# A change to a kernel

A Trainium2 kernel in raw Bass. Each change is traced through the code before it is run; then its result is given, and at the end why.

## The inputs

From the reference program:

~~~python
D_MODEL = 1024
BATCH = 1
SEQ = 128
DEPTH = 2
DEC_BATCH = 1
DEC_SEQ = 512
PAST_LEN = 128
GRID_W = 64
HEAD_DIM = 64
N_HEADS_A = 8
N_KV_HEADS = 2
Q_PER_KV = N_HEADS_A // N_KV_HEADS
N_HEADS_R = 8
D_ATTN = N_HEADS_A * HEAD_DIM
D_KV = N_KV_HEADS * HEAD_DIM
D_RWKV = N_HEADS_R * HEAD_DIM
WINDOW = 128
BLOCK = 128
ROPE_BASE = 10000.0
DECAY_RANK = 64
ICLR_RANK = 64
GATE_RANK = 128
CONV_W = 3
DECAY_SCALE = 0.606531
GN_EPS = 64e-5
N_KEYS = 128
N_EXPERTS = N_KEYS * N_KEYS
PEER_HEADS = 8
PEER_TOPK = 16
D_QUERY = 256
HALF_Q = D_QUERY // 2
PEER_CHUNK = 128
N_MOD = 6
EPS = 1e-6
NEG_INF = -1e30
D_IN = D_ATTN + 2 * D_KV + 3 * D_RWKV + 2 * DECAY_RANK + 2 * ICLR_RANK + GATE_RANK
kernel_name = "hybrid_dit_swa_rwkv7_peer_step"
~~~

The reference program's inputs, by name, type and shape:

~~~text
x_prompt: float32 [1, 128, 1024]
x_sample: float32 [1, 512, 1024]
cache_k: float32 [1, 2, 128, 2, 64]
cache_v: float32 [1, 2, 128, 2, 64]
state_rwkv: float32 [1, 2, 2, 8, 64, 64]
c: float32 [1, 1024]
c_ctx: float32 [1024]
w_mod: float32 [2, 1024, 6144]
b_mod: float32 [2, 6144]
norm1: float32 [2, 1024]
norm2: float32 [2, 1024]
w_in: float32 [2, 1024, 2688]
q_norm: float32 [2, 64]
k_norm: float32 [2, 64]
sink: float32 [2, 8]
conv_rkv: float32 [2, 3, 1536]
w0: float32 [2, 2, 512]
w2: float32 [2, 2, 64, 512]
a0: float32 [2, 2, 512]
a2: float32 [2, 2, 64, 512]
g2: float32 [2, 128, 512]
k_k: float32 [2, 512]
k_a: float32 [2, 512]
r_k: float32 [2, 8, 64]
ln_x_g: float32 [2, 512]
ln_x_b: float32 [2, 512]
w_out: float32 [2, 1024, 1024]
w_query: float32 [2, 1024, 2048]
sub_keys: float32 [2, 2, 128, 128]
expert_u: float32 [2, 16384, 1024]
expert_v: float32 [2, 16384, 1024]
~~~

## The kernel

This version passes the check below. Parts that the changes do not touch are left out, as marked.

~~~python
from contextlib import ExitStack, contextmanager
import numpy as np
import concourse.bass as bass
from concourse import mybir
F32 = mybir.dt.float32
F32R = mybir.dt.float32r
BF16 = mybir.dt.bfloat16
U32 = mybir.dt.uint32
ALU = mybir.AluOpType
ACT = mybir.ActivationFunctionType
AX = mybir.AxisListType
P = 128
# ... lines 13 to 19 stand in the diff
HALF = T // 2
LAYERS = 2
HD = 64
HEADS = 8
D_R = 512
RB = D_R // P
IN_BLOCKS = 21
Q_BLOCKS = 16
OUT_BLOCKS = 8
W_BLOCKS = IN_BLOCKS + OUT_BLOCKS + Q_BLOCKS
Z_K, Z_V, Z_RKV, Z_WD, Z_AD, Z_GD = 4, 5, 6, 18, 19, 20
N_KEYS = 128
TOPK = 16
EPS = 1e-6
GN_EPS = 64e-5
DECAY = 0.606531
CHUNK = 64
CHUNKS = T // CHUNK
LEVELS = 6
N_MASKS = 5 + LEVELS
MIN_F32 = -3.0e38
FIRST_SEM = 110
SEGMENTS = ((0, 0, CTX), (1, CTX, T))
STAGES = []
_PV = [("norm1", KB), ("norm2", KB), ("q_norm", 1), ("k_norm", 1), ("conv", 36), ("a0", 8),
       ("k_k", 4), ("k_a", 4), ("r_k", 4), ("ln_g", 4), ("ln_b", 4), ("b_mod", 48), ("sink", 8), ("w0", 8)]
PV = {}
_at = 0
for _n, _w in _PV:
    PV[_n] = (_at, _at + _w)
    _at += _w
NPV = _at
@contextmanager
def stage(nc, *names):
    sems = [nc.alloc_semaphore(n, num=FIRST_SEM + i) for i, n in enumerate(names)]
    STAGES.append(names[0])
    with nc.Block(name="stage_%s_%d" % (names[0], len(STAGES)), no_gpsimd_drain=True) as block:
        yield (block, *sems)
    nc.all_engine_barrier(sems_to_clear=range(FIRST_SEM, FIRST_SEM + len(sems)))
    for sem in sems:
        nc.release_semaphore(sem)
class Names:
    pass
class Chain:
    def __init__(self, eng, sem, base=0):
        self.eng, self.sem, self.base, self.n = eng, sem, base, 0
    def __call__(self, ins):
        self.n += 1
        ins.then_inc(self.sem, 1)
        self.eng.wait_ge(self.sem, self.base + self.n)
    def mark(self, ins):
        self.n += 1
        ins.then_inc(self.sem, 1)
        return self.base + self.n
def bcast(ap, axis, n):
    ap = ap.unsqueeze(axis)
    shape = list(ap.shape)
    shape[axis] = n
    return ap.broadcast_to(shape)
def prologue(nc, s):
    CH = 4
    N = LAYERS * 48 // CH
    W = CH * P
    U = 3
    with ExitStack() as mem:
        cond = mem.enter_context(nc.sbuf_tensor("cond", [P, KB, 2], F32))
        tanh_c = mem.enter_context(nc.sbuf_tensor("tanh_c", [P, KB, 2], F32))
        w = mem.enter_context(nc.sbuf_tensor("mod_w", [P, U, KB, W], F32))
        w_hi = mem.enter_context(nc.sbuf_tensor("mod_w_hi", [P, U, KB, W], F32R))
        w_lo = mem.enter_context(nc.sbuf_tensor("mod_w_lo", [P, U, KB, W], F32R))
        rows = mem.enter_context(nc.sbuf_tensor("mod_rows", [4, U, W], F32))
        ps = mem.enter_context(nc.psum_tensor("mod_ps", [4, U, W], F32))
# ... lines 92 to 94 left out
        with stage(nc, *["p_" + n for n in names]) as (block, *sems):
# ... lines 96 to 98 left out
            def _(sp):
# ... lines 100 to 106 left out
                for n in range(U, N):
                    sp.wait_ge(e["split"], n - U + 1)
                    load(n)
                    if n == 8:
                        sp.dma_start(s.pv[:], s.d["pv"][0]).then_inc(e["pv_in"], 16)
                        for dst, src in ((s.ones, s.d["ones"]), (s.blk, s.d["blk"])):
                            sp.dma_start(dst[:], src).then_inc(e["const_in"], 16)
# ... lines 114 to 137 left out
            def _(pe):
# ... lines 139 to 147 left out
                def turn(n):
                    pe.wait_ge(e["rows_ready"], n + 1)
                    for c in range(CH):
                        at = 4 * (CH * n + c)
                        last = nc.tensor.matmul(ps_t[:, at:at + 4], rows[:, n % U, c * P:(c + 1) * P], s.ident[0:4, 0:4],
# ... lines 153 to 275 left out
def mixer_input(nc, s, layer, hi, lo, cum):
    order = [Z_AD, Z_WD] + [Z_RKV + 4 + b for b in range(4)] + [Z_RKV + 8 + b for b in range(4)] + \
            [Z_RKV + b for b in range(4)] + [Z_K, 0, 1, 2, 3, Z_V, Z_GD]
    N, BEHIND = len(order), 3
# ... lines 280 to 285 left out
    def tap(zn, j):
        at = PV["conv"][0] + 12 * j + zn - Z_RKV
        return s.pv[:, at:at + 1]
# ... lines 289 to 292 left out
    with ExitStack() as mem:
        def sb(name, shape, dt=F32):
            return mem.enter_context(nc.sbuf_tensor("mi_" + name + s.run, shape, dt))
# ... lines 296 to 314 left out
        with stage(nc, *["mi_" + n for n in names]) as (block, *sems):
# ... lines 316 to 348 left out
            def _(pe):
# ... lines 350 to 382 left out
                def rates(which, b):
# ... lines 384 to 391 left out
                    for q in range(2):
                        for d in range(2):
                            r = slice(64 * d, 64 * d + 64)
# ... lines 395 to 573 left out
            def _(dve):
# ... lines 575 to 592 left out
                def shifted(zn, j):
                    src, dst = z[:, zn, :], conv_out[zn]
                    for _, a, c in SEGMENTS:
                        to, at = ((a + 1, c), (a, c - 1))[::1 if j == 0 else -1]
                        last = v.scalar_tensor_tensor(dst[:, to[0]:to[1]], src[:, at[0]:at[1]], tap(zn, j),
                                                      dst[:, to[0]:to[1]], ALU.mult, ALU.add)
# ... lines 599 to 619 left out
                for n in range(N):
                    if order[n] in conv_out:
                        dve.wait_ge(e["out"], n + 1)
                        at = link.mark(shifted(order[n], 0))
                    if 3 <= n + 2 < N:
                        low(n + 2)
                    if order[n] in conv_out:
                        dve.wait_ge(e["chain"], at)
# ... lines 628 to 658 left out
                    if n in (14, 15):
                        d = n - 14
                        dve.wait_ge(e["kmod"], 4 * d + 4)
                        at = link.mark(v.tensor_tensor(kmod[d], kmod[d], rk[:, 4:8, :], ALU.mult))
                    if 15 <= n < 19:
                        b = n - 15
                        if b == 0:
                            dve.wait_ge(e["chain"], at)
# ... lines 667 to 680 left out
def attention(nc, s, layer):
    with ExitStack() as mem:
        def sb(name, shape):
            return mem.enter_context(nc.sbuf_tensor("at_" + name + s.run, shape, F32))
# ... lines 685 to 693 left out
        with mem.enter_context(ExitStack()) as inner:
            ps = inner.enter_context(nc.psum_tensor("rope_ps" + s.run, [P, 5, LAT], F32))
            ps_v = inner.enter_context(nc.psum_tensor("rope_psv" + s.run, [P, 2, 4 * P], F32))
            with stage(nc, "rope_loaded", "rope_kv_out", "rope_rotated", "rope_v_ready", "rope_cos",
# ... lines 698 to 700 left out
                def _(sp):
                    for dst, src in ((rope, s.d["rope"]), (swap, s.d["swap"]),
                                     (ck, s.d["cache_k"][bass.ds(layer, 1)].rearrange("a p n -> p (a n)")),
                                     (cv, s.d["cache_v"][bass.ds(layer, 1)].rearrange("a p n -> p (a n)"))):
                        sp.dma_start(dst[:], src).then_inc(loaded, 16)
# ... lines 706 to 764 left out
        SLOTS, PART = 3, HEADS // 2
        N = 2 * TILES
# ... lines 767 to 772 left out
        with stage(nc, "at_scores", "at_masked", "at_negated", "at_top", "at_exp", "at_den", "at_inverse",
# ... lines 774 to 776 left out
            def half(n):
                return slice((n % 2) * HD, (n % 2) * HD + HD)
            def tile(part):
                return slice(part // 2 * P, part // 2 * P + P)
            @block.tensor
            def _(pe):
                def score(part, q):
# ... lines 784 to 787 left out
                    for n in (2 * p, 2 * p + 1):
                        nc.tensor.matmul(ps_s[:, n % 4, 0:3 * P], s.z[half(n), p, tile(part)],
                                         k_tiles[half(n), m:m + 3, :].rearrange("p a n -> p (a n)"), start=True, stop=True)
                    for n in (2 * p, 2 * p + 1):
                        nc.tensor.matmul(ps_s[:, n % 4, 3 * P:4 * P], s.z[half(n), p, tile(part)], ck[half(n), :],
# ... lines 793 to 803 left out
                def values(pair):
# ... lines 805 to 808 left out
                    for k in range(4):
                        for n in (2 * p, 2 * p + 1):
                            v_k = (v_tiles[:, m + k, :] if k < 3 else cv[:])[:, half(n)]
                            ins = nc.tensor.matmul(ps_o[half(n), m % 2, p, :], v_k, pt[:, n % 4, k * P:(k + 1) * P],
# ... lines 813 to 827 left out
            def _(dve):
# ... lines 829 to 843 left out
                def divide(part, q):
                    pair = slice(2 * q, 2 * q + 2)
# ... lines 846 to 901 left out
def rwkv_stream(nc, s, w, d):
# ... lines 903 to 922 left out
    st.X = (st.X0, st.X1)
# ... lines 924 to 934 left out
def token(st, i):
    return slice(st.tile[i] * P, st.tile[i] * P + P)
def rwkv_scan(nc, s, w, layer):
# ... lines 938 to 943 left out
    with stage(nc, *["r%d_%s" % (d, n) for d in range(2) for n in names]) as (block, *sems):
# ... lines 945 to 959 left out
        def by_head(st, bank, half):
            return st.ps[:, bank:bank + 2, 256 * half:256 * half + 256].rearrange("p h (b t) -> p h b t", b=RB)
# ... lines 962 to 964 left out
        def _(act):
            def decays(st, i):
# ... lines 967 to 971 left out
                for dst, at, sign in ((st.W_ex, outer, -DECAY), (st.W_inv, inner, DECAY), (st.W_in, inner, -DECAY)):
                    nc.scalar.activation(dst.rearrange("p b (c t) -> p b c t", c=2), st.cum[:, :, c:c + 2, at:at + CHUNK],
                                         ACT.Exp, scale=sign).then_inc(e["w_ready"], 1)
            def tokens(st, i, n, dst, sign):
                act.wait_ge(st.e["tr_done"], 3 * i + n)
                for q in range(2):
                    nc.scalar.activation(pairs(dst)[:, :, 2 * q:2 * q + 2, :],
# ... lines 979 to 1005 left out
        def _(pool):
            def rk(st, i, n):
# ... lines 1008 to 1014 left out
                dst, a, b = ((st.kT, st.W_inv, st.kmod), (st.rT, st.W_in, s.rkv[:, 0:4, :]))[n]
                nc.gpsimd.tensor_tensor(dst, a, b[:, :, token(st, i)], ALU.mult).then_inc(e["rk_ready"], 1)
# ... lines 1017 to 1028 left out
        def _(dve):
# ... lines 1030 to 1038 left out
            def cut(dst, src, mask, done):
                v.tensor_tensor(pairs(dst), src, mask, ALU.mult).then_inc(done, 1)
            def corner(st, i, lv):
                dve.wait_ge(st.e["q_done"], LEVELS * i + lv)
                cut(st.X[lv % 2], by_head(st, 0, 0), st.mask4(5 + lv), st.e["x_ready"])
# ... lines 1044 to 1126 left out
        def _(pe):
            mm, tr = nc.tensor.matmul, nc.tensor.transpose
            def rows(n):
                return slice(CHUNK * n, CHUNK * n + CHUNK)
            def pair_product(st, bank, half, left, right):
                for b in range(RB):
                    for h, c in quads:
                        last = mm(by_head(st, bank, half)[rows(c), h, b, :], left[rows(h), b, rows(c)],
# ... lines 1135 to 1145 left out
            def level_product(st, bank, lv, left, right):
                for b in range(RB):
                    for h, c in quads:
                        j, at, to = h * RB + b, (c + h * lv) % 2, (c + h * (lv + 1)) % 2
                        last = mm(by_head(st, bank, 0)[rows(to), h, b, :], left[rows(at), j, :], right[rows(at), j, :],
# ... lines 1151 to 1157 left out
            def to_tokens(st, src):
                for b in range(RB):
                    last = tr(st.ps[:, 2 + b // 2, 256 + b % 2 * P:256 + b % 2 * P + P], src[:, b, :], s.ident[:])
# ... lines 1161 to 1163 left out
            for i in range(TILES):
# ... lines 1165 to 1177 left out
                for lv in range(LEVELS):
                    for st in streams:
# ... lines 1180 to 1186 left out
                        level_product(st, 0, lv, st.UT, st.X[lv % 2]).then_inc(e["q_done"], 1)
                        if lv < LEVELS - 1:
# ... lines 1189 to 1192 left out
                            level_product(st, 2, lv, st.X[lv % 2], st.UT).then_inc(e["qt_done"], 1)
# ... lines 1194 to 1259 left out
def rwkv(nc, s, layer, cum):
    with ExitStack() as work:
# ... lines 1262 to 1283 left out
        with stage(nc, "rw_loaded") as (block, loaded):
            @block.sync
            def _(sp):
                for dst, src in ((w.masks, s.d["r_masks"]), (w.ident2, s.d["ident2"])):
                    sp.dma_start(dst[:], src).then_inc(loaded, 16)
                sp.wait_ge(loaded, 32)
        rwkv_scan(nc, s, w, layer)
def finish_mixer(nc, s, layer, hi, lo):
# ... lines 1292 to 1299 left out
    def half(ap, q):
        return ap[:, q * HALF:(q + 1) * HALF]
    with ExitStack() as mem:
# ... lines 1303 to 1309 left out
        names = ["w_in0", "w_in1", "w_in2", "w_in3", "g2_in", "sel_in", "bonus_in", "x_low_in", "x_high_in", "tanh", "sig",
                 "attn_hi", "attn_lo_v", "attn_lo_p", "w_hi", "w_lo", "mean", "centred", "sq", "summed", "ms", "sqrt", "root",
                 "gate", "gate_g", "gated_bonus", "scaled", "wide", "normed", "mixed", "mixed_hi", "mixed_lo", "done", "added"]
        with stage(nc, *["fm_" + n for n in names]) as (block, *sems):
# ... lines 1314 to 1335 left out
            def _(pe):
                mm = nc.tensor.matmul
                def mean(b):
                    if b >= 2:
                        pe.wait_ge(e["centred"], b - 1)
                    for q in range(2):
                        last = mm(side[:, b % 2, q, 0:HALF], s.blk[:], half(y[:, b, :], q), start=True, stop=True)
                    last.then_inc(e["mean"], 1)
                def gate(b):
# ... lines 1345 to 1351 left out
                    for q in range(2):
                        last = mm(gate_ps[b % 2][:, q, 0:HALF], g2[:, b * P:(b + 1) * P], half(gd, q), start=True, stop=True)
                    last.then_inc(e["gate"], 1)
                def sums():
                    pe.wait_ge(e["sel_in"], 32)
                    for b in range(RB):
                        pe.wait_ge(e["sq"], b + 1)
                        for q in range(2):
                            last = mm(ps[0:8, 0, q, 0:HALF], sel[:, 10 * b:10 * b + 8], half(squares[:, b, :], q),
                                      start=(b == 0), stop=(b == RB - 1))
                    last.then_inc(e["summed"], 1)
                def widen(b):
# ... lines 1364 to 1367 left out
                    for q in range(2):
                        pe.wait_ge(e["root"], q + 1)
                        mm(side[:, b % 2, q, 0:HALF], wide[0:8, b * P:(b + 1) * P], half(root, q), start=True,
# ... lines 1371 to 1395 left out
                gate(0)
                sums()
                gate(1)
                gate(2)
                gate(3)
# ... lines 1401 to 1412 left out
            def _(act):
# ... lines 1414 to 1421 left out
                def take_gate(b):
                    act.wait_ge(e["gate"], b + 1)
# ... lines 1424 to 1435 left out
                for q in range(2):
                    act.wait_ge(e["ms"], q + 1)
                    nc.scalar.activation(half(root, q), half(root, q), ACT.Sqrt).then_inc(e["sqrt"], 1)
# ... lines 1439 to 1468 left out
            def _(dve):
# ... lines 1470 to 1484 left out
                def gated_bonus(b):
                    dve.wait_ge(e["gate"], b + 1)
# ... lines 1487 to 1492 left out
                for q in range(2):
                    v.tensor_scalar(half(root, q), ps[0:8, 0, q, 0:HALF], 1.0 / HD, GN_EPS, ALU.mult,
                                    ALU.add).then_inc(e["ms"], 1)
                gated_bonus(1)
                for q in range(2):
                    dve.wait_ge(e["sqrt"], q + 1)
                    v.reciprocal(half(root, q), half(root, q)).then_inc(e["root"], 1)
                gated_bonus(2)
                gated_bonus(3)
                for b in range(RB):
                    dve.wait_ge(e["scaled"], b + 1)
                    for q in range(2):
                        dve.wait_ge(e["wide"], 2 * b + q + 1)
                        v.tensor_tensor(half(product[:, b, :], q), half(scaled[:, b, :], q), side[:, b % 2, q, 0:HALF],
# ... lines 1507 to 1520 left out
def query_scores(nc, s, layer, hi, lo, best, best_f, u_raw, banks):
    U, N = 2, Q_BLOCKS
    with ExitStack() as mem:
        def sb(name, shape, dt=F32):
            return mem.enter_context(nc.sbuf_tensor("qry_" + name + s.run, shape, dt))
# ... lines 1526 to 1592 left out
                        nc.vector.memset(idle[:], 0.0)
                    for u in range(U):
                        dve.wait_ge(e["sc_done"], i * U + (U + u + 1))
                        nc.vector.tensor_copy(sc[:], score_ps[:, u, 0:TILES, :]).then_inc(e["sc_taken"], 1)
                        dve.wait_ge(e["sc_taken"], i * U + (U + u + 1))
                        best_keys(nc, link, sc, val[:], idx[:], best, best_f, bass.ds(i * U + u, 1))
            @block.tensor
            def _(pe):
                pe.sem_inc(e["done"], U)
                pe.sem_inc(e["sc_done"], U)
                with pe.Fori(0, N // U) as i:
                    for u in range(U):
                        pe.wait_ge(e["low"], i * U + (u + 1))
                        pe.wait_ge(e["taken"], i * U + (u + 1))
                        for kb in range(KB):
                            ins = matmul_split(nc, ps[:, u], w_hi[:, u, kb], w_lo[:, u, kb], hi[:, kb], lo[:, kb],
                                               kb == 0, kb == KB - 1)
                        ins.then_inc(e["done"], 1)
                    pe.wait_ge(e["keys_in"], 16)
                    for u in range(U):
                        pe.wait_ge(e["taken"], i * U + (U + u + 1))
                        pe.wait_ge(e["sc_taken"], i * U + (u + 1))
                        for m in range(TILES):
                            last = nc.tensor.matmul(score_ps[:, u, m, :], q[:, u, m * P:(m + 1) * P], keys[:, u, :],
                                                    start=True, stop=True)
                        last.then_inc(e["sc_done"], 1)
def best_keys(nc, link, sc, val, idx, best, best_f, row):
    v = nc.vector
    link()
    for m in range(TILES):
        last = v.max(val[:, m, 0:8], sc[:, m, :])
    link(last)
    for m in range(TILES):
        v.max_index(idx[:, m, 0:8], val[:, m, 0:8], sc[:, m, :])
        last = v.match_replace(sc[:, m, :], val[:, m, 0:8], sc[:, m, :], MIN_F32)
    link(last)
    for m in range(TILES):
        last = v.max(val[:, m, 8:16], sc[:, m, :])
    link(last)
    for m in range(TILES):
        last = v.max_index(idx[:, m, 8:16], val[:, m, 8:16], sc[:, m, :])
    link(last)
    v.tensor_copy(best[:, :, row, :].rearrange("p m a k -> p m (a k)"), val)
    return v.tensor_copy(best_f[:, :, row, :].rearrange("p m a k -> p m (a k)"), idx)
def matmul_latent(nc, out, w_hi, w_lo, hi, lo, first, last):
    for n, (a, b) in enumerate(((w_hi, hi), (w_hi, lo), (w_lo, hi))):
        ins = nc.tensor.matmul(out, a, b, start=(first and n == 0), stop=(last and n == 2))
    return ins
def experts(nc, s, layer, norm, query):
    H, K = HEADS, TOPK
    SLOTS = H * K
    B, S, N = 4, 2, 16
    QUADS = N // B
    LEAD, ROWS = 20, 3
    CHUNKS = P // N
    TURN = ROWS * CHUNKS
    X = LAT - DENSE
    BLOCK, G = P // 4, 3
    FIRST_CHUNKS = CHUNKS - X // N
    ALL_CHUNKS = DENSE // N
    ALL_GROUPS = DENSE // B
    HALF_GROUPS = BLOCK // B
    HALVES = DENSE // BLOCK
    TAIL = LEAD + ALL_CHUNKS * ROWS
    PIECE = 32
    PIECES = P // PIECE
    R, A = 4, 4
    U, AHEAD = 7, 4
    JOBS = SLOTS + X * SLOTS // P
    X_JOBS = JOBS - SLOTS
    CTX_JOBS = range(X_JOBS // 2, X_JOBS // 2 + SLOTS)
    modulate_next = layer + 1 < LAYERS
    POOL_LOW = (1, 3)
    OWN_LOW = tuple(r for r in range(R) if r not in POOL_LOW)
# ... lines 1667 to 1673 stand in the diff
    TURN_AT, WEIGHTS_AT = 13, (9, 18)
    def tile_of(c):
        return LTILES if c < FIRST_CHUNKS else 1 + (c - FIRST_CHUNKS) // CHUNKS
    def column_of(c):
        return c * N if c < FIRST_CHUNKS else (c - FIRST_CHUNKS) % CHUNKS * N
# ... lines 1679 to 1685 stand in the diff
        def sb(name, shape, dt=F32):
            return mem.enter_context(nc.sbuf_tensor("tk_" + name + s.run, shape, dt))
        hi, lo = sb("h2_hi", [P, KB, T], F32R), sb("h2_lo", [P, KB, T], F32R)
        norm(hi, lo)
        u_raw = sb("u_raw", [P, 3, KB, P])
        u_hi, u_lo = sb("u_hi", [P, 2, KB, P], F32R), sb("u_lo", [P, 2, KB, P], F32R)
        act_e = sb("act_e", [P, 2, DENSE])
        picked, gate, dots = sb("picked", [P, JOBS], U32), sb("gate", [P, JOBS]), sb("dots", [P, JOBS])
        fetched, h_x = sb("fetched", [P, U - 1, D]), sb("h_x", [P, D])
        shape = [P, TILES, 2 * HEADS, TOPK]
        best, best_f = sb("best", shape), sb("best_f", shape, BF16)
        ps = whole.enter_context(nc.psum_tensor("ex_ps" + s.run, [P, 8, 512], F32))
        query(hi, lo, best, best_f, u_raw, ps)
        one_hot = sb("one_hot", [P, 2, 2, QUADS, P, B], BF16)
        iota_b, ranks_b = sb("iota_b", [P, P, B], BF16), sb("ranks_b", [P, K], BF16)
        top, top_i = sb("top", [P, H, K]), sb("top_i", [P, H, K], U32)
        slot = sb("slot", [P, 2, H, K], BF16)
        ghk = sb("ghk", [P, 3, SLOTS])
        den, idle = sb("den", [P, H]), sb("idle", [P, 1])
        num_hk, g_hk = sb("num_hk", [P, 2, P], BF16), sb("g_hk", [P, DENSE])
        grid = sb("grid", [P, G, P, BLOCK])
    cand = room[:, 0:H * K * K].rearrange("p (h a) -> p h a", h=H)
    hot = room[:, 0:H * K * K // 2].bitcast(BF16).rearrange("p (h a b) -> p h a b", h=H, a=K)
    slot_i = room[:, 1024:1280].bitcast(U32).rearrange("p (c h k) -> p c h k", c=2, h=H)
    on_j = room[:, 2048:3072].rearrange("p (u t n) -> p u t n", u=S, t=B)
    on_i = room[:, 3072:4096].rearrange("p (u t n) -> p u t n", u=S, t=B)
    iota = room[:, 2048:2176]
    sc = room[:, 4096:4736].rearrange("p (m n) -> p m n", m=TILES)
    val = room[:, 4736:4816].rearrange("p (m n) -> p m n", m=TILES)
    idx = room[:, 4816:4896].bitcast(U32).rearrange("p (m n) -> p m n", m=TILES)
    number = room[:, 1280:1408]
    number_i = room[:, 1408:1536].bitcast(U32)
    rows = [fetched[:, k] for k in range(U - 1)] + [room[:, 4096:5120]]
    with ExitStack() as mem:
        def sb(name, shape, dt=F32):
            return mem.enter_context(nc.sbuf_tensor("ex_" + name + s.run, shape, dt))
        sum_c, sum_x = sb("sum_c", [P, D]), sb("sum_x", [P, D])
# ... lines 1723 to 1729 stand in the diff
        v_hi, v_lo = sb("v_hi", [P, R, D], F32R), sb("v_lo", [P, R, D], F32R)
        wa_hi, wa_lo = sb("wa_hi", [P, R, DENSE], F32R), sb("wa_lo", [P, R, DENSE], F32R)
    a, g_in = (a0, a1), (g0, g1)
    with ExitStack() as mem:
        ps_a = ps[:, 0:2, 0:DENSE]
        ps_hx = ps[:, 4:6, :].rearrange("p q n -> p (q n)")
        ps_h = ps[:, 2:4, :].rearrange("p q n -> p (q n)")
        ps_g = ps[:, 4:6, :].rearrange("p u (n t) -> p u n t", t=B)
        ps_t = ps[:, 6, 0:3 * P].rearrange("p (k n) -> p k n", k=3)
        score_ps = ps[:, 4:8, :].rearrange("p (c b) (m n) -> p c (b m) n", c=2, n=N_KEYS)
        ps_c = ps[:, 0:2, :].rearrange("p q (b n) -> p (q b) n", n=P)
        ps_x = ps[:, 2, :].rearrange("p (b n) -> p b n", n=X)
        names = ["u_in0", "u_in1", "u_in2", "u_hi", "u_split", "a_done", "gelu", "a_out0", "a_out1", "iota_in", "pv_in",
                 "chain", "late", "exp_in", "exped", "chosen", "turned", "copied", "hot", "spread", "grid_ps", "taken",
                 "stored0", "stored1", "stored2", "h_tok", "hx_tok", "hx_in", "picked", "row0", "row1", "row2", "row3", "row4", "row5", "row6", "dotted", "dots_gelu", "gated",
                 "summed", "x_in0", "x_in1", "v_in0", "v_in1", "v_in2", "v_in3", "ag_in0", "ag_in1", "v_hi", "v_split", "v_low",
                 "wa", "wa_hi", "wa_split", "y_done", "y_last", "y_used", "turned_c"]
        with stage(nc, *["ex_" + n for n in names]) as (block, *sems):
            e = dict(zip(names, sems))
            u_in, a_out, stored = [e["u_in%d" % k] for k in range(3)], (e["a_out0"], e["a_out1"]), [e["stored%d" % k] for k in range(G)]
            row_in = [e["row%d" % k] for k in range(U)]
            v_in, ag_in = [e["v_in%d" % k] for k in range(R)], (e["ag_in0"], e["ag_in1"])
            def wait_low(eng, turn, r):
                own = OWN_LOW if r in OWN_LOW else POOL_LOW
                eng.wait_ge(e["v_split" if r in OWN_LOW else "v_low"], turn * len(own) + (own.index(r) + 1))
            @block.sync
            def _(sp):
                def load(r):
                    if r < N_KEYS:
                        if r >= 3:
                            sp.wait_ge(e["u_split"], r - 2)
                        sp.dma_start(u_raw[:, r % 3], s.d["expert_u"][layer * N_KEYS + r]).then_inc(u_in[r % 3], 16)
                def store(r):
                    sp.wait_ge(e["gelu"], r + 1)
                    sp.dma_start(s.d["act_spill"][r // A, :, r % A], act_e[:, r % 2]).then_inc(a_out[r % 2], 16)
                def put(q, i):
                    sp.wait_ge(e["taken"], S + (q + 1) * HALF_GROUPS)
                    sp.dma_start(s.d["grid"][i * PIECE // A:(i + 1) * PIECE // A, :, (q - FIRST_CHUNKS * N // BLOCK) % HALVES].rearrange("g j r t -> j g (r t)"),
                                 grid[:, q % G, i * PIECE:(i + 1) * PIECE].rearrange("p (g r) t -> p g (r t)", r=A)
                                 ).then_inc(stored[q % G], 16)
                def load_v(r):
                    if r >= R:
                        wait_low(sp, r // R - 1, r % R)
                    sp.dma_start(v_raw[:, r % R], s.d["expert_v"][layer * N_KEYS + r]).then_inc(v_in[r % R], 16)
                def load_ag(i):
                    h = i % 2
                    if i >= 2:
                        sp.wait_ge(e["wa"], A * (i - 1))
                    sp.dma_start(a[h][:], s.d["act_spill"][i]).then_inc(ag_in[h], 16)
                    sp.dma_start(g_in[h][:], s.d["grid"][i]).then_inc(ag_in[h], 16)
                sp.wait_ge(s.x_away, 16)
                sp.dma_start(iota, s.d["iota"]).then_inc(e["iota_in"], 16)
                if modulate_next:
                    sp.dma_start(s.pv[:], s.d["pv"][layer + 1]).then_inc(e["pv_in"], 16)
                for r in range(LEAD):
                    load(r + 3)
                    store(r)
                for c in range(ALL_CHUNKS):
                    for j in range(ROWS):
                        r = LEAD + c * ROWS + j
                        load(r + 3)
                        if j < 2 and c >= 2:
                            put(c // 2 - 1, 2 * (c % 2) + j)
                        store(r)
                for n, r in enumerate(range(TAIL, N_KEYS)):
                    load(r + 3)
                    for i in (2 * n, 2 * n + 1) if n < PIECES // 2 else ():
                        put(HALVES - 1, i)
                    if n == 3:
                        sp.wait_ge(e["spread"], ALL_GROUPS)
                        sp.wait_ge(e["taken"], S + ALL_GROUPS)
# ... lines 1801 to 1821 left out
            def _(pe):
                def row(base, at, blocks):
                    k = at % 2
                    if blocks[0] == 0:
                        pe.wait_ge(e["u_split"], base + (at + 1))
                        if at >= 2:
                            pe.wait_ge(e["gelu"], base + (at - 1))
                    for kb in blocks:
                        last = matmul_latent(nc, ps_a[:, k], u_hi[:, k, kb], u_lo[:, k, kb], hi[:, kb, CTX:CTX + DENSE], lo[:, kb, CTX:CTX + DENSE],
# ... lines 1831 to 1840 left out
                def turn(n):
                    pe.wait_ge(e["chosen"], n)
                    for n in range(3):
                        last = nc.tensor.transpose(ps_t[:, n, :], ghk[:, n, :], s.ident[:])
                    last.then_inc(e["turned"], 1)
                def chunk(base, groups, c):
                    at, n = LEAD + c * ROWS, c * B
                    row(base, at, range(0, 6))
                    group(groups, n)
                    row(base, at, range(6, 8))
                    row(base, at + 1, range(0, 4))
                    group(groups, n + 1)
                    row(base, at + 1, range(4, 8))
                    row(base, at + 2, range(0, 2))
                    group(groups, n + 2)
                    row(base, at + 2, range(2, 8))
                    group(groups, n + 3)
                def second(turn, r, blocks):
# ... lines 1859 to 1863 left out
                    for b in blocks:
# ... lines 1865 to 1870 left out
                        c = slice(b * P, (b + 1) * P)
                        last = matmul_latent(nc, ps[:, b, 0:DENSE], v_hi[:, k, c], v_lo[:, k, c], wa_hi[:, k], wa_lo[:, k], first, final)
# ... lines 1873 to 1881 left out
                for at in range(LEAD):
                    row(0, at, range(KB))
                    if at == TURN_AT:
                        turn(1)
                        for kb in range(KB):
                            for k in range(P // X):
                                for part in (hi, lo):
                                    last = nc.tensor.matmul(ps_hx[k * X:(k + 1) * X, kb * P:(kb + 1) * P],
                                                            part[:, kb, T - X:T].bitcast(F32), s.ident[:],
# ... lines 1891 to 1893 left out
                for c in range(FIRST_CHUNKS):
# ... lines 1895 to 1897 left out
                with pe.Fori(0, LTILES - 2) as m:
                    for c in range(CHUNKS):
                        if c == CHUNKS - 1:
                            turn(m + 3)
                        chunk(m * TURN, m * (P // B), FIRST_CHUNKS + c)
                for c in range(ALL_CHUNKS - CHUNKS, ALL_CHUNKS):
                    chunk(0, 0, c)
                for at in range(TAIL, N_KEYS):
                    row(0, at, range(KB))
# ... lines 1907 to 1921 left out
                for b in range(KB):
                    for k in range(P // X):
                        last = nc.tensor.matmul(ps_x[:, b, :], sum_x[:, b * P:(b + 1) * P], s.ident[:, k * X:(k + 1) * X],
                                                start=k == 0, stop=k == P // X - 1)
                last.then_inc(e["turned_c"], 1)
            @block.scalar
            def _(act):
# ... lines 1929 to 1944 left out
                def weights(m):
                    act.wait_ge(e["exp_in"], m + 1)
                    nc.scalar.activation(ghk[:, 2, :], ghk[:, 2, :], ACT.Exp).then_inc(e["exped"], 1)
                def widen(n):
                    c, q, u = n // QUADS, n % QUADS, n % S
                    at = token_of(c) + q * B
# ... lines 1951 to 1954 left out
                    for t in range(B):
                        last = nc.scalar.activation(on_i[:, u, t], one_hot[:, c % 2, 0, q, :, t], ACT.Copy,
                                                    scale=g_hk[:, at + t:at + t + 1])
                    last.then_inc(e["spread"], 1)
                def take(n):
                    q, at = n // HALF_GROUPS, n % HALF_GROUPS
                    act.wait_ge(e["grid_ps"], n + 1)
                    if at == 0 and q >= G:
                        act.wait_ge(stored[q % G], q // G * (PIECES * 16))
                    nc.scalar.activation(grid[:, q % G, :, at * B:(at + 1) * B], ps_g[:, n % S], ACT.Copy).then_inc(e["taken"], 1)
# ... lines 1965 to 1990 left out
                for c in range(ALL_CHUNKS):
# ... lines 1992 to 1995 left out
                    if c >= FIRST_CHUNKS and column_of(c) == 5 * N and tile_of(c) < LTILES - 1:
# ... lines 1997 to 2030 left out
            def _(pool):
# ... lines 2032 to 2036 left out
                def fetch(n):
                    k, of = n % U, n % JOBS
                    if n == CTX_JOBS.start:
                        pool.wait_ge(e["picked"], 2)
# ... lines 2041 to 2044 left out
                    nc.gpsimd.indirect_dma_start(rows[k], None, s.d["rows_u" if n < JOBS else "expert_rows"],
                                                 bass.IndirectOffsetOnAxis(ap=picked[:, of:of + 1], axis=0)).then_inc(row_in[k], 16)
# ... lines 2047 to 2050 left out
                for r in range(LEAD + 2):
                    low(r)
                    if r == TURN_AT + 2:
                        pool.wait_ge(e["picked"], 1)
                        for n in range(AHEAD):
                            fetch(n)
                    if r > TURN_AT + 2 and r - TURN_AT - 3 < EARLY_DOTS:
                        fetch(r - TURN_AT - 3 + AHEAD)
                for n in range(LEAD - TURN_AT - 1, EARLY_DOTS):
# ... lines 2060 to 2080 left out
                for n in range(sums_of(N_KEYS - 1).start + AHEAD, JOBS):
                    fetch(JOBS + n)
                for k in range(U):
                    pool.wait_ge(row_in[k], (2 * JOBS - k + U - 1) // U * 16)
                nc.gpsimd.dma_reset(range(row_in[0].num, row_in[0].num + U))
            @block.vector
            def _(dve):
                v = nc.vector
                link = Chain(dve, e["chain"])
                def settle(ins):
                    link(ins)
                    v.memset(idle[:], 0.0)
                def search(m, place):
                    g = ghk[:, 2, :].rearrange("p (h k) -> p h k", k=K)
                    pairs = best[:, m].rearrange("p (h c) k -> p h c k", c=2)
                    pairs_f = best_f[:, m].rearrange("p (h c) k -> p h c k", c=2)
                    def candidates():
                        settle(v.tensor_tensor(cand.rearrange("p h (a b) -> p h a b", a=K),
                                               bcast(pairs[:, :, 0, :], 3, K), bcast(pairs[:, :, 1, :], 2, K), ALU.add))
                    def top16(heads):
                        for h in heads:
                            last = v.max(top[:, h, 0:8], cand[:, h, :])
                        settle(last)
                        for h in heads:
                            v.max_index(top_i[:, h, 0:8], top[:, h, 0:8], cand[:, h, :])
                            last = v.match_replace(cand[:, h, :], top[:, h, 0:8], cand[:, h, :], MIN_F32)
                        settle(last)
                        for h in heads:
                            last = v.max(top[:, h, 8:16], cand[:, h, :])
                        settle(last)
                        for h in heads:
                            last = v.max_index(top_i[:, h, 8:16], top[:, h, 8:16], cand[:, h, :])
                        settle(last)
                    def ranks():
                        if place == 2:
                            dve.wait_ge(e["turned"], 2)
                        v.tensor_tensor(g, top[:], top[:, :, 0:1].broadcast_to([P, H, K]),
                                        ALU.subtract).then_inc(e["exp_in"], 1)
                        v.tensor_scalar(slot_i[:, 0], top_i[:], 4, None, ALU.logical_shift_right)
                        link(v.tensor_scalar(slot_i[:, 1], top_i[:], K - 1, None, ALU.bitwise_and))
                        link(v.tensor_copy(slot[:], slot_i[:]))
                    def numbers(c):
                        link(v.tensor_tensor(hot, bcast(slot[:, c], 3, K), bcast(bcast(ranks_b[:], 1, K), 1, H), ALU.is_equal))
                        link(v.tensor_tensor(hot, hot, bcast(pairs_f[:, :, c, :], 2, K), ALU.mult))
                        link(v.tensor_reduce(ghk[:, c, :].rearrange("p (h k) -> p h k", k=K), hot, AX.X, ALU.add))
                    def shares():
                        dve.wait_ge(e["exped"], place + 1)
                        link(v.tensor_reduce(den[:], g, AX.X, ALU.add))
                        link(v.reciprocal(den[:], den[:]))
                    def normalise():
                        shares()
                        v.tensor_tensor(g, g, bcast(den[:], 2, K), ALU.mult).then_inc(e["chosen"], 1)
                    def keep():
                        dve.wait_ge(e["turned"], 1 if place == 0 else max(place, 2))
                        v.tensor_copy(num_hk[:], ps_t[:, 0:2])
                        n = DENSE - (m - 1) * P if m == LTILES else P
                        link(v.tensor_copy(g_hk[:, (m - 1) * P:(m - 1) * P + n], ps_t[:, 2, 0:n]))
                    def count():
                        link(v.tensor_scalar(number, ghk[:, 0], float(P), float(layer * N_KEYS * P), ALU.mult, ALU.add))
                    def pick():
                        shares()
                        v.tensor_tensor(gate[:, CTX_JOBS.start:CTX_JOBS.stop].rearrange("p (h k) -> p h k", k=K), g,
                                        bcast(den[:], 2, K), ALU.mult)
                        count()
                        ins = v.tensor_tensor(picked[:, CTX_JOBS.start:CTX_JOBS.stop], number, ghk[:, 1], ALU.add)
                        ins.then_inc(e["picked"], 1)
                        dve.wait_ge(e["picked"], 2)
                    def pick_x():
                        count()
                        link(v.tensor_tensor(number_i, number, ghk[:, 1], ALU.add))
                        dve.wait_ge(e["chosen"], 1)
# ... lines 2152 to 2162 stand in the diff
                             lambda: (top16((6, 7)), ranks()), lambda: numbers(0), lambda: numbers(1)]
                    return first + ([pick] if m == 0 else [normalise, pick_x, keep] if m == LTILES else [normalise, keep])
                def one_hots(c):
                    if c >= 2:
                        dve.wait_ge(e["spread"], (c - 1) * QUADS)
                    at = column_of(c)
                    for n in range(2):
                        last = v.tensor_tensor(one_hot[:, c % 2, n], bcast(iota_b[:], 1, QUADS),
                                               bcast(num_hk[:, n, at:at + N].rearrange("p (q t) -> p q t", t=B), 2, P), ALU.is_equal)
                    last.then_inc(e["hot"], 1)
                def dot(n):
                    row, h = rows[n % U], ps_h if n in CTX_JOBS else h_x[:]
                    dve.wait_ge(row_in[n % U], n // U * 16 + 16)
                    if n == 0:
                        dve.wait_ge(e["hx_in"], 1)
                    if n == CTX_JOBS.start:
                        dve.wait_ge(e["h_tok"], 1)
                    v.tensor_tensor_reduce(row, row, h, 1.0, 0.0, ALU.mult, ALU.add, dots[:, n:n + 1]).then_inc(e["dotted"], 1)
                def weigh(r):
                    if r % A == 0:
                        dve.wait_ge(ag_in[r // A % 2], r // A // 2 * 32 + 32)
                    if r >= 2:
                        dve.wait_ge(e["wa_split"], r - 1)
                    h, k = r // A % 2, r % A
                    v.tensor_tensor(wa[:, r % 2].rearrange("p (n t) -> p n t", t=BLOCK),
                                    a[h][:, k].rearrange("p (n t) -> p n t", t=BLOCK), g_in[h][:, :, k, :],
                                    ALU.mult).then_inc(e["wa"], 1)
                def low_v(r):
                    dve.wait_ge(e["v_hi"], r + 1)
                    v.tensor_tensor(v_lo[:, r % R], v_raw[:, r % R], v_hi[:, r % R].bitcast(F32),
                                    ALU.subtract).then_inc(e["v_split"], 1)
                def low_wa(r):
                    dve.wait_ge(e["wa_hi"], r + 1)
                    v.tensor_tensor(wa_lo[:, r % R], wa[:, r % 2], wa_hi[:, r % R].bitcast(F32),
                                    ALU.subtract).then_inc(e["wa_split"], 1)
                def add_row(n):
                    k = (JOBS + n) % U
                    total = sum_c if n in CTX_JOBS else sum_x
                    dve.wait_ge(row_in[k], (JOBS + n) // U * 16 + 16)
                    if n in (0, CTX_JOBS.start):
                        v.tensor_scalar(total[:], rows[k], dots[:, n:n + 1], None, ALU.mult).then_inc(e["summed"], 1)
                    else:
                        dve.wait_ge(e["summed"], n)
                        v.scalar_tensor_tensor(total[:], rows[k], dots[:, n:n + 1], total[:],
                                               ALU.mult, ALU.add).then_inc(e["summed"], 1)
                late = Chain(dve, e["late"])
                def settle_late(ins=None):
                    if ins is not None:
                        late(ins)
                    v.memset(idle[:], 0.0)
                dve.wait_ge(e["iota_in"], 16)
                v.tensor_copy(iota_b[:], bcast(iota, 2, B))
                v.tensor_copy(ranks_b[:], iota[:, 0:K]).then_inc(e["copied"], 1)
                dve.wait_ge(e["copied"], 1)
                for u in range(2):
                    late(v.tensor_copy(sc, score_ps[:, u, 0:TILES, :]))
                    late(best_keys(nc, settle_late, sc, val, idx, best, best_f, slice(2 * H - 2 + u, 2 * H - 1 + u)))
                for part in search(LTILES, 0):
                    part()
                one_hots(0)
                first_tile, context = search(1, 1), search(0, 2)
                for n, part in enumerate(first_tile[:-1]):
                    part()
                    if n < EARLY_DOTS:
                        dot(n)
                for c in range(ALL_CHUNKS):
                    m = tile_of(c)
                    for n in dots_of[c][:2]:
                        dot(n)
                    if m == LTILES:
                        for part in context[2 * c:2 * c + 2]:
                            part()
                        if c == FIRST_CHUNKS - 1:
# ... lines 2236 to 2261 left out
                for r in range(LAG, N_KEYS):
                    prepare(r)
                    if r == LAG:
                        dve.wait_ge(e["dots_gelu"], 1)
                        v.tensor_tensor(dots[:], dots[:], gate[:], ALU.mult).then_inc(e["gated"], 1)
# ... lines 2267 to 2276 left out
                for b in range(KB):
# ... lines 2278 to 2280 left out
                    latent = s.x[:, b, CTX:CTX + DENSE]
                    last = v.scalar_tensor_tensor(latent, ps[:, b, 0:DENSE], s.mod[:, 5 * KB + b, 1:2], latent, ALU.mult, ALU.add)
# ... lines 2283 to 2289 left out
                for b in range(KB):
                    v.scalar_tensor_tensor(s.x[:, b, T - X:T], ps_x[:, b], s.mod[:, 5 * KB + b, 1:2], s.x[:, b, T - X:T],
# ... lines 2292 to 2296 left out
def build(nc, d):
    STAGES.clear()
    with ExitStack() as mem:
        def sb(name, *shape):
            return mem.enter_context(nc.sbuf_tensor(name, [P, *shape], F32))
# ... lines 2302 to 2311 left out
        for layer in range(LAYERS):
            s.run = str(layer)
            with ExitStack() as mixers:
# ... lines 2315 to 2317 left out
                s.rkv = mixers.enter_context(nc.sbuf_tensor("rk" + s.run, [P, KB, T], F32))
# ... lines 2319 to 2325 left out
            experts(nc, s, layer, lambda hi, lo: rms_modulate(nc, s, "n2", s.gain2, 3 * KB, hi, lo),
                    lambda *to: query_scores(nc, s, layer, *to))
# ... lines 2328 to 2365 left out
        before = (a < b) if d == 0 else (a > b)
# ... lines 2367 to 2427 left out
def kernel(**inputs):
# ... lines 2429 to 2436 left out
    dram["grid"] = nc.dram_tensor("grid_scratch", (N_KEYS // 4, P, DENSE // 32, 4, 32), F32, kind="Internal").ap()
    dram["act_spill"] = nc.dram_tensor("act_spill", (N_KEYS // 4, P, 4, DENSE), F32, kind="Internal").ap()
# ... lines 2439 to 2449 left out
~~~

## The check

Each version is built for the chip and then run in the instruction-level simulator with its race detector on. The run must end, and the outputs must be finite and agree with the reference within bounds. A version can fail by a data race, a semaphore race, a deadlock, NaN or inf, wrong values, a read of memory that it has not written, or a refusal by the build. The simulator fills memory that was never written with NaN and refuses most reads of bytes that still belong to an earlier tile. The race detector takes semaphore waits and drains, with what follows from them, as order. Queue order serves between TensorE's matmuls and transposes, except in the row-tile case below; on another engine it does not order a compute instruction's write after an earlier compute instruction's read, whatever the distance. It also counts as data races, when nothing orders them, two engines on one PSUM bank and 32-partition quadrant, reads included; two matmuls from different row tiles of one tiling mode into one bank and quadrant; and two Pool instructions in which different Q7 cores both read or both write the same 16 partitions, the cores being counted from each operand's start partition. A wait on an engine's compute instruction covers its earlier compute instructions. Most reads of SBUF or PSUM bytes last written under another tensor's name are refused, padding included.

## Change 1, to the kernel above

~~~diff
--- before.py
+++ after.py
@@ -13,7 +13,7 @@
 D = 1024
 KB = D // P
 CTX, LAT = 128, 512
-DENSE = 448
+DENSE = 480
 T = CTX + LAT
 TILES = T // P
 LTILES = LAT // P
@@ -1667,7 +1667,7 @@
     EARLY_DOTS = 6
     bounds = [EARLY_DOTS]
     for c in range(ALL_CHUNKS):
-        bounds.append(bounds[-1] + (3 if c < FIRST_CHUNKS else 5 + c % 2))
+        bounds.append(bounds[-1] + (3 if c < FIRST_CHUNKS else 4 + c % 2))
     dots_of = [range(bounds[c], bounds[c + 1]) for c in range(ALL_CHUNKS)]
     LAST_DOTS = 6
     late_dots = range(bounds[-1], JOBS)
@@ -1679,7 +1679,7 @@
     def token_of(c):
         return DENSE - FIRST_CHUNKS * N + c * N if c < FIRST_CHUNKS else (c - FIRST_CHUNKS) * N
     def sums_of(r):
-        return range((r - 2) * 3 // 2, (r - 1) * 3 // 2) if r >= 2 else range(0)
+        return range((r - 2) * 5 // 4, (r - 1) * 5 // 4) if r >= 2 else range(0)
     room = s.x[:].rearrange("p b t -> p (b t)")
     whole = ExitStack()
     with ExitStack() as mem:
@@ -1723,7 +1723,7 @@
         a1 = sb("a1", [P, A, DENSE])
         sb("spare", [P, 6400])
         g1 = sb("g1", [P, HALVES, A, BLOCK])
-        sb("apart", [P, 6272])
+        sb("apart", [P, (69632 + 8 * DENSE - 33792 - 32 * DENSE) // 4])
         sb("kept", [P, 3 * JOBS + U * D])
         v_raw, a0, g0 = sb("v_raw", [P, R, D]), sb("a0", [P, A, DENSE]), sb("g0", [P, HALVES, A, BLOCK])
         wa = sb("wa", [P, 2, DENSE])
@@ -2152,11 +2152,10 @@
                         half = X_JOBS // 2
                         for k in range(2):
                             to = slice(CTX_JOBS.stop * k, CTX_JOBS.stop * k + half)
-                            for src, dst, at in ((P - X, 0, 0), (P - X // 2, X // 2, 0), (P - X, P - X, X_JOBS),
-                                                 (P - X // 2, P - X // 2, X_JOBS)):
-                                cols, n = slice(at + k * half, at + k * half + half), X // 2
-                                v.tensor_copy(gate[dst:dst + n, to], ghk[src:src + n, 2, cols])
-                                last = v.tensor_copy(picked[dst:dst + n, to], number_i[src:src + n, cols])
+                            for q in range(P // X):
+                                dst, cols = slice(q * X, q * X + X), slice(q * X_JOBS + k * half, q * X_JOBS + k * half + half)
+                                v.tensor_copy(gate[dst, to], ghk[P - X:P, 2, cols])
+                                last = v.tensor_copy(picked[dst, to], number_i[P - X:P, cols])
                         last.then_inc(e["picked"], 1)
                         dve.wait_ge(e["picked"], 1)
                     first = [lambda: (candidates(), top16((0, 1))), lambda: top16((2, 3)), lambda: top16((4, 5)),
~~~

### Trace

1. The hunks in order.
- Hunk 1: DENSE 448 → 480. It reaches X, FIRST_CHUNKS, ALL_CHUNKS, HALVES, TAIL, JOBS, CTX_JOBS, the act_e/a/g/wa/g_hk shapes, ps_a, ps_hx, ps_x and both DRAM scratch tensors.
- Hunk 2: `bounds` in later chunks grows by 4 + c % 2 instead of 5 + c % 2. It sets `dots_of` and `late_dots`.
- Hunk 3: `sums_of` slope 3/2 → 5/4.
- Hunk 4: the `apart` pad becomes a formula.
- Hunk 5: `pick_x` copies `gate` and `picked` in P // X pieces of X partitions.

2. Constants, old then new. X: 64, 32. FIRST_CHUNKS = 8 - X // 16: 4, 6. ALL_CHUNKS: 28, 30. ALL_GROUPS: 112, 120. HALVES: 14, 15. TAIL = 20 + 3 * ALL_CHUNKS: 104, 110. JOBS = 128 + X: 192, 160. X_JOBS: 64, 32. CTX_JOBS: range(32, 160), range(16, 144).

3. Do the chunks still cover the tokens? For c = 0..5 `token_of` gives 384..464, and `column_of` gives 0..80 in tile 4. For c = 6..29 tokens are 0..368 in tiles 1 to 3. The PE's Fori makes 2 trips of 8 chunks (6..21), then `range(22, 30)` follows. The total is 30. `keep` at m = 4 copies n = 480 - 384 = 96 columns into `g_hk[:, 384:480]`. Coverage is exact.

4. Grid stores. `put(c // 2 - 1, ...)` gives q = 0 at c = 2 and c = 3, and q = 13 at c = 28 and 29. The tail puts q = 14 = HALVES - 1. The target index is (q - 6*16//32) % 15 = (q - 3) % 15, so q = 0, 1, 2 go to 12, 13, 14 and q = 3 goes to 0. This matches `token_of`.

5. PSUM. `ps_hx[k * X:(k + 1) * X, ...]` now starts at partitions 0, 32, 64 and 96, one column quadrant each. By the Trainium skill's PSUM page a first matmul clears only its bank and the quadrants it writes. Here the hi/lo pair of one (kb, k) is finished before the next pair starts in that quadrant. `ps_x` with n = 32 makes 16 columns groups in bank 2, of which b = 0..7 are used. Four matmuls with start at k = 0 and stop at k = 3 sum the four partition groups. Both uses are legal.

6. The new `pick_x` loop. half = 16. For k = 0, `to` is 0:16; for k = 1 it is 144:160, the end of JOBS. q = 0..3 writes partitions 32q..32q+31. The source columns for k = 0 are 32q..32q+15 and for k = 1 are 32q+16..32q+31. Together the 4 groups cover all 128 slots of the tokens in partitions 96..127, which are the last 32 latent tokens. Each copy has one SBUF input and starts on a quadrant. `picked` is U32 and so is `number_i`. The preceding `link(...)` and the wait on `chosen` order the sources. One increment of `picked` remains, after both k.

7. Space. hi, lo, u_raw, u_hi and u_lo take 40960 + 12288 + 16384 = 69632 bytes, and act_e takes 8 * 480 = 3840. Over the same range lie sum_c and sum_x at 8192, a1 and g1 at 7680 each, and spare at 25600. The pad formula gives (73472 - 33792 - 15360) / 4 = 6080 floats, and 6272 at DENSE 448. So `kept` still starts where `picked` starts, with 3 * 160 + 7 * 1024 floats over picked, gate, dots, fetched and h_x.
The second scope ends at 73472 + 30592 + v_raw 16384 + a0 7680 + g0 7680 + wa 3840 + v_hi/v_lo 32768 + wa_hi/wa_lo 15360 = 187776 bytes, against 185600 before. With s.x at 20480 this is 208256, below about 208 KiB. The small persistent tensors in lines 2302 to 2311 are left out; pv at 584, mod at 384 and three constants of 512 bytes are among them. The total cannot be closed from printed lines, but nothing shown exceeds the limit.

8. The dots. EARLY_DOTS = 6. The bounds with 3 per chunk for c < 6 are 6, 9, 12, 15, 18, 21, 24. Then 24 chunks add 12 * 4 + 12 * 5 = 108, which gives 132, and `late_dots` is range(132, 160). The distribution of those 28 late dots is in left-out lines. `sums_of(127)` is range(125 * 5 // 4, 126 * 5 // 4) = range(156, 157), and the pool's tail fetches from 160 = JOBS, so that loop is empty. No sum index passes 159.

9. CTX_JOBS.start moved from 32 to 16 in hunk 1. Does the first context dot still come after the context's pick? `fetch` holds it: `if n == CTX_JOBS.start: pool.wait_ge(e["picked"], 2)`. The first increment of `picked` is in `pick_x` (place 0), and the second is in `pick()`, the last part of `context = search(0, 2)`.
`first` has six parts: candidates with top16((0, 1)); top16((2, 3)); top16((4, 5)); top16((6, 7)) with ranks; numbers(0); numbers(1). `pick` is index 6. The DVE runs `for part in context[2 * c:2 * c + 2]`: c = 0 runs 0 and 1, c = 1 runs 2 and 3, c = 2 runs 4 and 5, and c = 3 runs index 6, the pick.

10. In the same loop body the dots come first: `for n in dots_of[c][:2]: dot(n)`, then `if m == LTILES:` and the context parts. Trips:
- c = 0: dots_of = 6..8, dots 6 and 7 before the parts.
- c = 1: 9..11, dots 9 and 10.
- c = 2: 12..14, dots 12 and 13.
- c = 3: 15..17, dots 15 and 16 before context[6].
Dot 16 has n % U = 2 and waits for `row_in[2]` at 16 // 7 * 16 + 16 = 48. The increments of row2 are fetches 2, 9 and 16, 16 each, so 48 needs fetch(16). The pool queue holds fetch(16) until `picked` reaches 2. At that point `picked` is 1, and the second increment is in `pick()`, which stands behind dot(16) in the DVE's own instruction stream.

11. Can anything else release it? The printed writers of `picked` are only `pick_x` and `pick`. The closing `dma_reset` of the row semaphores comes at the pool's end, after further waits. The DVE sequence up to dot(16) is fully printed apart from what follows the parts in each trip; context[6] is reached only in trip c = 3 and has no earlier call. The old numbers show what was lost: with bounds 6, 9, 12, 15, 18, 23, 29, 34, job 32 fell in c = 6, well after the pick in c = 3. Now job 16 falls as the second dot of c = 3, one step ahead of it. The wait cycle is DVE dot(16) → pool fetch(16) → DVE pick().

12. Weighing. Mapping, stores, PSUM layout and the split copies all hold, and the overlay pad tracks DENSE. Space is tight but nothing printed breaks it. The cycle of steps 9 to 11 depends on no timing and is met in layer 0. The forecast is that the run stops with the vector engine at the row semaphore for job 16 and the Pool engine at `picked` >= 2.

Verdict before the run: it deadlocks (chance of passing: 3 in 100).

### Result

The version deadlocked.

~~~text
DeadlockException: Deadlock detected!
simulate(): machine quiescent with 6 timeline(s) still parked — deadlock:
  Core 0: PL waits for DVE, DVE waits for PL.
  The program has branches, so an instruction said to be still to come may never run.
  Core 0: PL is stuck at I-17609 (EventSemaphore, just before kernel.py:2045): ex_picked (Sem138) is 1 and must be >= 2. DVE I-19615 (TensorTensor, kernel.py:2145) would add 1, but comes 7 instructions after I-19605, where DVE is stuck; 2 more instructions would add to it.
  Core 0: DVE is stuck at I-19605 (EventSemaphore, just before kernel.py:2179): ex_row2 (Sem141) is 32 and must be >= 48. PL I-17612 (DMACopy, kernel.py:2045) would add 16, but comes 2 instructions after I-17609, where PL is stuck; 89 more instructions would add to it.
  Core 0: PE is stuck at I-11932 (EventSemaphore, just before kernel.py:1639): ex_u_split (Sem114) is 29 and must be >= 30. PL I-17618 (TensorTensor, kernel.py:2035) would add 1, but comes 5 instructions after I-17609, where PL is stuck; 226 more instructions would add to it.
  Core 0: SP is stuck at I-10153 (DMACopy, kernel.py:1761): ex_u_split (Sem114) is 29 and must be >= 30. PL I-17618 (TensorTensor, kernel.py:2035) would add 1, but comes 5 instructions after I-17609, where PL is stuck; 226 more instructions would add to it.
  Core 0: ACT is stuck at I-15163 (Activation, kernel.py:1964): ex_grid_ps (Sem130) is 12 and must be >= 13. PE I-11956 (Matmult, kernel.py:1839) would add 1, but comes 23 instructions after I-11932, where PE is stuck; 163 more instructions would add to it.
~~~

## Trying a fix

Steps 9 to 11 found this fault: DVE's ex_row2, 32 of 48, is dot(16) waiting for fetch(16); Pool's ex_picked, 1 of 2, is fetch(16) waiting for pick(). The dot schedule must put job 16 and its fetch well after trip c = 3.

~~~diff
--- before.py
+++ after.py
@@ -1668,5 +1668,5 @@
     bounds = [EARLY_DOTS]
     for c in range(ALL_CHUNKS):
-        bounds.append(bounds[-1] + (3 if c < FIRST_CHUNKS else 4 + c % 2))
+        bounds.append(bounds[-1] + (1 if c < FIRST_CHUNKS else 5))
     dots_of = [range(bounds[c], bounds[c + 1]) for c in range(ALL_CHUNKS)]
     LAST_DOTS = 6
~~~

Bounds become 6 to 12 over six first chunks, so job 16 falls in c = 6, three trips after pick(). Then 24 chunks of 5 end at 132 as before, leaving the late dots, sums and space untouched. Fetching four ahead, Pool likely meets fetch(16) around chunk 6. The risk is left-out code tied to FIRST_CHUNKS, such as the place of the third exp, or a second fault behind the deadlock. Chance of passing: 66 in 100.

The patched version passed the check.

The run confirms that the deadlock is gone; the patched version was not run on a chip. The patch cures the fault: bounds 7 to 12 put dot 16 last in c = 6, after `pick` in c = 3. It moves 12 dots out of the first six chunks. "must put job 16 and its fetch well after trip c = 3" asks too much: dot 16 has to follow `pick`, and nothing that `pick` needs may stand behind `fetch(16)` in Pool's queue. Pool's chunk for `fetch(16)` was a guess at left-out lines.

## Why change 1 failed

The rule comes from semaphore waits and queue order: a wait can be met only if the increment it needs does not stand, directly or through another engine, behind that wait in the waiting engine's own queue. Before the change the order of lines was the same, but the first context job, 32, fell in c = 6 (29 to 33), after the pick in c = 3. By the code the semaphore waits can never be met on a chip either, so it would hang (not run).

The trace in hindsight. The forecast was right, and steps 9 to 11 decided it; they hold. The recount agrees: 187776 bytes in the second scope, a pad of 6080 floats, bounds ending at 132 and 28 late dots. Step 7 rested on left-out lines for the small persistent tensors; the build and the patched version settle that space sufficed. Step 5 rested on unprinted start flags for `ps_hx`, and step 8 left the late dots to unprinted lines. The patched version, which keeps the other edits and the same 28 late dots (132 to 159), settles both for the simulator.

To carry over. When a size change moves the index at which a job starts to need another engine's result, recompute the trip in which that job falls, and check that the producer of the result does not stand, directly or through another engine, behind the job's wait in the waiting engine's own queue.
